# A change to a kernel

A Trainium2 kernel in Tile. Each change is traced through the code before it is run; then its result is given, and at the end why.

## The inputs

From the reference program:

~~~python
D_MODEL = 1024
BATCH = 1
SEQ = 2048
DEPTH = 2
CHUNK = 64
PLE_DIM = 256
N_A = DEPTH // 2
N_B = DEPTH - N_A
POOL_WINDOWS = (2, 4, 8, 16)
N_POOL_GROUPS = len(POOL_WINDOWS)
POOL_GROUP_DIM = D_MODEL // N_POOL_GROUPS
POOL_WMAX = max(POOL_WINDOWS)
SB_HEADS = 16
SB_HEAD_DIM = D_MODEL // SB_HEADS
SB_SCALE = SB_HEAD_DIM ** -0.5
Q_BLOCK = 128
EPS = 1e-6
kernel_name = "yoco_pool_stickbreaking_hybrid"
_drawn_inputs = setup_inputs
def setup_inputs(seed: int = 0) -> dict:
    key = jax.random.key(seed)
    ks = jax.random.split(key, 20)
    D, C = D_MODEL, POOL_GROUP_DIM
    f32 = jnp.float32
    def nrm(k, shape, fan_in, gain=1.0):
        return jax.random.normal(k, shape, f32) * (gain * fan_in ** -0.5)
    def gain(k, shape):
        return 1.0 + 0.05 * jax.random.normal(k, shape, f32)
    return {
        "x": jax.random.normal(ks[0], (BATCH, SEQ, D), f32),
        "p": jax.random.normal(ks[1], (DEPTH, BATCH, SEQ, PLE_DIM), f32),
        "a_norm": gain(ks[2], (N_A, D)),
        "a_w_in": nrm(ks[3], (N_A, D, 2 * D), D),
        "a_w_group": nrm(ks[4], (N_A, N_POOL_GROUPS, C, C), C),
        "a_scale": gain(ks[5], (N_A, D)),
        "a_w_out": nrm(ks[6], (N_A, D, D), D, 0.5),
        "kv_norm": gain(ks[7], (D,)),
        "w_kv": nrm(ks[8], (D, 2 * D), D),
        "k_norm": gain(ks[9], (SB_HEAD_DIM,)),
        "b_norm": gain(ks[10], (N_B, D)),
        "b_w_in": nrm(ks[11], (N_B, D, 2 * D), D),
        "b_q_norm": gain(ks[12], (N_B, SB_HEAD_DIM)),
        "b_w_out": nrm(ks[13], (N_B, D, D), D, 0.5),
        "ple_w": nrm(ks[14], (DEPTH, PLE_DIM, D), PLE_DIM, 0.5),
        "ple_gate_w": nrm(ks[15], (DEPTH, D, D), D),
    }
def setup_inputs(seed=0):
    import zlib
    import numpy as np
    out = dict(_drawn_inputs(seed))
    spreads = {}
    factors = {'a_norm': 3.169,
     'a_scale': 4.426,
     'kv_norm': 6.002,
     'k_norm': 8.0,
     'b_norm': 5.954,
     'b_q_norm': 8.0}
    for name, (base, spread) in spreads.items():
        noise = np.random.default_rng([zlib.crc32(name.encode()), seed]).standard_normal(out[name].shape)
        drawn = base * np.exp(spread * noise) if base else spread * noise
        out[name] = __import__('jax').numpy.asarray(drawn.astype(out[name].dtype))
    for name, factor in factors.items():
        out[name] = (out[name] * factor).astype(out[name].dtype)
    return out
~~~

## The kernel

This version passes the check below. Parts that the changes do not touch are left out, as marked.

~~~python
from contextlib import ExitStack
import concourse.bass as bass
import concourse.tile as tile
from concourse import mybir
from concourse._compat import with_exitstack
from concourse.masks import make_identity
F32 = mybir.dt.float32
F32R = mybir.dt.float32r
AF = mybir.ActivationFunctionType
ALU = mybir.AluOpType
AX = mybir.AxisListType
P = 128
D = 1024
S = 2048
KT = D // P
NH = 16
HD = 64
PLE = 256
W5 = 512
NSUB = S // W5
EPS = 1e-6
WIN = (2, 4, 8, 16)
HALO = 16
def f(ap):
    return ap.bitcast(F32)
@with_exitstack
def trunk_kernel(ctx, tc, x, p, a_norm, a_w_in, a_w_group, a_scale, a_w_out, kv_norm, w_kv,
                 k_norm, b_norm, b_w_in, b_q_norm, b_w_out, ple_w, ple_gate_w, out):
    nc = tc.nc
    V, A, G, T = nc.vector, nc.scalar, nc.gpsimd, nc.tensor
    cp = ctx.enter_context(tc.tile_pool(name="cp", bufs=1))
    dram = ctx.enter_context(tc.tile_pool(name="dram", bufs=1, space=bass.MemoryType.DRAM))
    ident = cp.tile([P, P], F32, name="ident")
    make_identity(nc, ident)
    ones = cp.tile([P, 1], F32, name="ones")
    V.memset(ones, 1.0)
    neghalf = cp.tile([P, 8], F32, name="neghalf")
    V.memset(neghalf, -0.5)
    rcnt = cp.tile([P, 4, HALO], F32, name="rcnt")
# ... lines 40 to 43 left out
    g_a = cp.tile([P, KT], F32, name="g_a")
    gains = cp.tile([P, 3 * KT], F32, name="gains")
    g_s, g_b, g_kv = (gains[:, i * KT : (i + 1) * KT] for i in range(3))
    gqk = cp.tile([P, 1], F32, name="gqk")
    qscale = cp.tile([P, NSUB * 4, NH], F32, name="qscale")
    r2all = cp.tile([P, NSUB, 4], F32, name="r2all")
    r2s = [r2all[:, s, :] for s in range(NSUB)]
    x2d = [[dram.tile([P, W5], F32, name=f"x2d{s}_{o}") for o in range(KT)] for s in range(NSUB)]
    x2p = [[dram.tile([P, 2, W5], F32, name=f"x2p{s}_{o}") for o in range(KT)] for s in range(NSUB)]
    zd = [[dram.tile([P, W5], F32, name=f"zd{s}_{o}") for o in range(KT)] for s in range(NSUB)]
    qd = [[dram.tile([P, 2, W5], F32, name=f"qd{s}_{m}") for m in range(NH // 2)] for s in range(NSUB)]
    kd = [[dram.tile([P, 2, W5], F32, name=f"kd{s}_{m}") for m in range(NH // 2)] for s in range(NSUB)]
    vd = [[dram.tile([8, P, 4, P], F32, name=f"vd{s}_{b}") for b in range(2)] for s in range(NSUB)]
    ve = [[dram.tile([4, W5], F32, name=f"ve{s}_{b}") for b in range(2)] for s in range(NSUB)]
    wod = [dram.tile([P, 2, 2, 4, P], F32, name=f"wod{o}") for o in range(KT)]
    wgd = [dram.tile([P, 2, 2, 4, P], F32, name=f"wgd{o}") for o in range(KT)]
    wzd = [dram.tile([P, 2, 2, 4, P], F32, name=f"wzd{o}") for o in range(KT)]
    wld = [dram.tile([P, 2, 2, P], F32, name=f"wld{o}") for o in range(KT)]
    wtd = {(kind, t, k): dram.tile([P, W5], F32, name=f"wt_{kind}{t}_{k}")
           for kind in "qkv" for t in (1, 2, 3, 4) for k in range(4)}
    def rsqrt_mean(out_ap, ss, n, pool, tag):
        w = ss.shape[-1]
        ms = pool.tile([P, w], F32, tag=tag + "ms", name="ms")
        G.tensor_scalar(out=ms, in0=ss, scalar1=1.0 / n, scalar2=EPS, op0=ALU.mult, op1=ALU.add)
        G.tensor_tensor(out=out_ap, in0=ms, in1=neghalf[:, 0:w], op=ALU.pow)
    state = {"w": 0, "first": True, "u": 0, "d": 0}
    split_once = {}
    def load_w(pools, src, kts, c0, n, gain=None, kept=None, stay=lambda ins: ins):
# ... lines 72 to 75 left out
        for k0 in range(0, kts, kk):
            state["u"] += 1
            pr = wpairs[state["u"] % 2].tile([P, 2, kk, n], F32R, tag="wpair", name="wpair")
# ... lines 79 to 82 left out
            raw = io.tile([P, kk, n], F32, tag="io", name="wraw")
# ... lines 84 to 94 left out
            if kept is not None:
                d = split_once[kept, c0, k0] = dram.tile([P, 2, kk, n], F32, name=f"{kept}_{c0}_{k0}")
                nc.sync.dma_start(out=d, in_=f(pr))
        return units
    def load_block(pools, src, base, gain, kind, block):
        wpairs = pools
        units = []
        for k in range(4):
            state["u"] += 1
            pr = wpairs[state["u"] % 2].tile([P, 2, 1, W5], F32R, tag="wpair", name="wpair")
            units.append(pr)
            raw = io.tile([P, W5], F32, tag="io", name="wraw")
            if block in (1, 2, 3, 4):
                nc.sync.dma_start(out=raw, in_=wtd[kind, block, k])
                A.copy(out=pr[:, 0, 0], in_=raw)
                state["w"] += 1
                (G if state["w"] % 2 else V).tensor_tensor(out=pr[:, 1, 0], in0=raw, in1=f(pr[:, 0, 0]),
                                                           op=ALU.subtract)
            else:
                row, half = {"11": (0, 0), "21": (4, 0), "22": (4, 1)}[block]
                col = base + (half ^ (kind == "v")) * W5
                nc.sync.dma_start(out=raw, in_=src[(row + k) * P : (row + k + 1) * P, col : col + W5])
                g = gain[:, row + k : row + k + 1]
                A.activation(out=pr[:, 0, 0], in_=raw, func=AF.Identity, scale=g)
                V.scalar_tensor_tensor(out=pr[:, 1, 0], in0=raw, scalar=g, in1=f(pr[:, 0, 0]),
                                       op0=ALU.mult, op1=ALU.subtract)
        return units
    def wst(units, kt, hl, c0, n=P):
        kk = units[0].shape[2]
        return units[kt // kk][:, hl, kt % kk, c0 : c0 + n]
    def product(pss_, units, acts, c0s, order=None, beside=(), begin=True, end=True):
        beside = iter(beside)
        order = order or range(len(acts))
        for kt in order:
            for ps, c0 in zip(pss_, c0s):
                T.matmul(ps, wst(units, kt, 0, c0), acts[kt][:, 0], start=(begin and kt == order[0]), stop=False)
                T.matmul(ps, wst(units, kt, 0, c0), acts[kt][:, 1], start=False, stop=False)
                T.matmul(ps, wst(units, kt, 1, c0), acts[kt][:, 0], start=False,
                         stop=(end and kt == order[-1]))
            next(beside, None)
        for _ in beside:
            pass
    io = ctx.enter_context(tc.tile_pool(name="io", bufs=10))
    act = ctx.enter_context(tc.tile_pool(name="act", bufs=22))
    wboth = ctx.enter_context(tc.tile_pool(name="wboth", bufs=6))
    psboth = ctx.enter_context(tc.tile_pool(name="psboth", bufs=2, space=bass.MemoryType.PSUM))
    def pair(nm):
        return act.tile([P, 2, W5], F32R, tag="act", name=nm)
    def load_q(c, h):
        qa = io.tile([P, W5], F32R, tag="io", name="qa")
        qb = io.tile([P, W5], F32R, tag="io", name="qb")
        rows = qd[c][h // 2][h % 2 * HD : (h % 2 + 1) * HD]
        for l in range(2):
            nc.sync.dma_start(out=f(qa)[l * HD : (l + 1) * HD], in_=rows[:, l])
            nc.sync.dma_start(out=f(qb)[(1 - l) * HD : (2 - l) * HD], in_=rows[:, l])
        return qa, qb
    def load_k(kc, h):
        kk = io.tile([P, W5], F32R, tag="io", name="kk")
        rows = kd[kc][h // 2][h % 2 * HD : (h % 2 + 1) * HD]
        for l in range(2):
            nc.sync.dma_start(out=f(kk)[l * HD : (l + 1) * HD], in_=rows[:, l])
        return kk
    def load_v(kc, h):
        vv = io.tile([P, 4, P], F32R, tag="io", name="vv")
        nc.sync.dma_start(out=f(vv), in_=vd[kc][h // 8][h % 8])
        return vv
    def stored(src):
        units = []
        for u in [src[:, 0], src[:, 1]] if len(src.shape) == 5 else [src]:
            pr = wboth.tile([P, 2, u.shape[2], P], F32R, tag="wpair", name="wpair")
            nc.sync.dma_start(out=f(pr), in_=u)
            units.append(pr)
        return units
    early = {"v": [], "s": []}
    with ExitStack() as st:
        wpair = st.enter_context(tc.tile_pool(name="wpair", bufs=6))
        wp = (wpair, wboth)
        t2 = st.enter_context(tc.tile_pool(name="t2", bufs=2))
        psd = st.enter_context(tc.tile_pool(name="psd", bufs=4, space=bass.MemoryType.PSUM))
        pst = st.enter_context(tc.tile_pool(name="pst", bufs=2, space=bass.MemoryType.PSUM))
        def dense():
            state["d"] += 1
            return (psd if state["d"] % 3 else psboth).tile([P, W5], F32, tag="psd", name="psd")
        def turned():
            return pst.tile([P, 4, P], F32, tag="pst", name="pst")
        def tmp(nm):
            return t2.tile([P, W5], F32, tag="tmp", name=nm, bufs=8)
        hp = st.enter_context(tc.tile_pool(name="hp", bufs=1))
        halo = [[hp.tile([P, HALO], F32, name=f"halo{o}_{i}") for i in range(2)] for o in range(KT)]
        for o in range(KT):
            V.memset(halo[o][0], 0.0)
        def bcast(r, nm, rb=None):
            ps = turned()
            for j in range(4):
                ins = T.transpose(ps[:, j, :], r[:, j : j + 1].to_broadcast([P, P]), ident)
                if j == 0:
                    tc.keep_in_program_order(ins)
            if rb is None:
                rb = t2.tile([P, W5], F32, tag="rb", name="rb" + nm, bufs=1)
            A.copy(out=rb, in_=ps.rearrange("q j t -> q (j t)"))
            return rb
        def split(pr, src, lo):
            A.copy(out=pr[:, 0], in_=src)
            lo.tensor_tensor(out=pr[:, 1], in0=src, in1=f(pr[:, 0]), op=ALU.subtract)
        late = []
        def settle():
            while late:
                late.pop(0)()
        chunk = [{"zs": {}, "m": {}, "fold": {}} for _ in range(NSUB)]
        def load_x(s, q):
            xs = chunk[s].setdefault("xs", [])
            xs.append([])
            for jp in range(2):
                xin = io.tile([P, 2, 2 * P], F32, tag="io", name="xin")
                t0 = s * W5 + jp * 2 * P
                ins = nc.sync.dma_start(
                    out=xin, in_=x[0, t0 : t0 + 2 * P, q * 2 * P : (q + 1) * 2 * P].rearrange("(j q) n -> q j n", q=P))
                if s:
                    tc.keep_in_program_order(ins)
                xs[q].append(xin)
        def prep(s):
            stay = (lambda ins: ins) if s else tc.keep_in_program_order
            xs, col = chunk[s]["xs"], chunk[s].setdefault("x", [])
            parts = t2.tile([P, 4, 4], F32, tag="parts", name="parts")
            def squares(q):
                for j in range(4):
                    stay(A.activation(out=tmp("junk")[:, 0 : 2 * P], in_=xs[q][j // 2][:, j % 2, :], func=AF.Square,
                                      accum_out=parts[:, q, j : j + 1]))
            def norm():
                r = t2.tile([P, 4], F32, tag="rx", name="rx")
                s2 = t2.tile([P, 2, 4], F32, tag="s2x", name="s2x")
                ss = t2.tile([P, 4], F32, tag="ssx", name="ssx")
                V.tensor_tensor(out=s2, in0=parts[:, 0:2], in1=parts[:, 2:4], op=ALU.add)
                V.tensor_tensor(out=ss, in0=s2[:, 0], in1=s2[:, 1], op=ALU.add)
                rsqrt_mean(r, ss, D, t2, "x")
                chunk[s]["r"] = r
# ... lines 231 to 252 left out
        def load_first(g):
            srcr = a_w_in[0].rearrange("(k q) n -> q k n", q=P)
            wz0["c0"] = D + g * 256
            for q in range(4):
                load_x(0, q)
                raw = (t2.tile([P, 2, 256], F32, tag="t4", name="wraw", bufs=3) if q < 3
                       else io.tile([P, 2, 256], F32, tag="io", name="wraw"))
                (nc.sync if q else nc.scalar).dma_start(out=raw, in_=srcr[:, 2 * q : 2 * q + 2, wz0["c0"] : wz0["c0"] + 256])
                wz0["raw"].append(raw)
        def first_weights(q):
            raw = wz0["raw"][q]
            state["u"] += 1
            pr = wp[state["u"] % 2].tile([P, 2, 2, 256], F32R, tag="wpair", name="wpair")
# ... lines 266 to 272 left out
            def store():
                d = split_once["wi", wz0["c0"], 2 * q] = dram.tile([P, 2, 2, 256], F32, name=f"wz0_{q}")
                nc.sync.dma_start(out=d, in_=f(pr))
# ... lines 276 to 281 left out
            def behind():
                for kt in range(KT):
                    next(lead, None)
                    if kt == 4:
                        wg.extend(load_w(wp, a_w_group[0, 3], 2, 0, 256, stay=tc.keep_in_program_order))
                    if kt > 2:
                        next(folded, None)
                    yield
                yield from folded
# ... lines 291 to 299 left out
                def load(raw=raw, p0=p0):
                    nc.sync.dma_start(
                        out=raw.rearrange("q e (k n) -> q (e k) n", k=2),
                        in_=a_w_in[0].rearrange("(k q) n -> q k n", q=P)[:, p0 : p0 + 4, g * 256 : (g + 1) * 256])
                load()
            return raws, wg
        def fold(g, raws, wg):
            units = chunk[0].setdefault("wu", {})[g] = []
            wts = []
            def across(i):
                pt = turned()
                for ct in range(2):
                    for e in range(2):
                        T.transpose(pt[:, 2 * ct + e, :], raws[i][:, e, ct * P : (ct + 1) * P], ident)
                wt = pair("wt")
                split(wt, pt.rearrange("q j t -> q (j t)"), V)
                wts.append(wt)
            def mapped(i):
# ... lines 318 to 327 left out
                pr = wp[state["u"] % 2].tile([P, 2, 2, 256], F32R, tag="wpair", name="wpair")
# ... lines 329 to 334 left out
                d = split_once["wi", g * 256, 2 * i] = dram.tile([P, 2, 2, 256], F32, name=f"wu_{g}_{i}")
# ... lines 336 to 364 left out
        def run_u(s, g, wu):
# ... lines 366 to 368 left out
            for k in range(2):
                o = 2 * g + k
                ub = t2.tile([P, HALO + W5], F32, tag="ub", name="ub", bufs=2)
# ... lines 372 to 375 left out
                while sh < win:
                    nx = t2.tile([P, HALO + W5], F32, tag="us", name="us", bufs=2)
# ... lines 378 to 384 left out
                if s == 0:
                    t0 = t2.tile([P, HALO], F32, tag="t0", name="t0")
# ... lines 387 to 393 left out
                else:
                    split(pr, po, V)
        def whole(prs, nm, place=None):
            ts = []
            for pr in prs:
                ts.append((place or tmp)(nm))
                G.tensor_tensor(out=ts[-1], in0=f(pr[:, 0]), in1=f(pr[:, 1]), op=ALU.add)
            return ts
# ... lines 402 to 416 left out
        def residual(s, ts, pss2):
            ck = chunk[s]
            for t, ps in zip(ts, pss2):
                V.tensor_tensor(out=t, in0=ps, in1=t, op=ALU.add)
            for t in ts:
                pr = pair("x1")
                split(pr, t, V)
                ck.setdefault("x1", []).append(pr)
        def fetch_p(s):
            chunk[s]["pin"] = pin = [io.tile([P, 2, PLE], F32, tag="io", name="pin") for _ in range(2)]
            for e in range(2):
                t0 = s * W5 + e * 2 * P
                nc.sync.dma_start(out=pin[e], in_=p[0, 0, t0 : t0 + 2 * P, :].rearrange("(j q) n -> q j n", q=P))
        def load_p(s):
            pin, col = chunk[s].pop("pin"), []
            for k in range(2):
                pt = turned()
                for j in range(4):
                    T.transpose(pt[:, j, :], pin[j // 2][:, j % 2, k * P : (k + 1) * P], ident)
                pr = pair("ple")
                split(pr, pt.rearrange("q j t -> q (j t)"), V)
                col.append(pr)
            chunk[s]["p"] = col
        def run_g(s, b, wg, wl):
# ... lines 441 to 445 left out
            def turning():
                for kt in range(KT):
                    if kt in (3, 6) and s % 2 == 0:
                        next(chunk[s]["nxt"], None)
                    yield
# ... lines 451 to 464 left out
            for k in range(2):
# ... lines 466 to 468 left out
                if o:
                    na = t2.tile([P, W5], F32, tag="acc", name="acc")
# ... lines 471 to 473 left out
        def norm2(s):
            ck = chunk[s]
            if "r2" not in ck:
                ps = turned()
                for j in range(4):
                    T.matmul(ps[:, 0, j : j + 1], ck["acc"][:, j * P : (j + 1) * P], ones, start=True, stop=True)
                ss = t2.tile([P, 4], F32, tag="ssx", name="ss2")
                A.copy(out=ss, in_=ps[:, 0, 0:4])
                rsqrt_mean(r2s[s], ss, D, t2, "x")
                ck["r2"] = r2s[s]
        def rj(s, j):
            return chunk[s]["r2"][:, j : j + 1]
        def out_tile(kind, s, b, j):
            if kind == "v" and s == NSUB - 1 and b:
                both = f(pair("vl"))
                chunk[s].setdefault("vl", {})[j] = both[:, 1]
                return both[:, 0]
            return t2.tile([P, W5], F32, tag="tmp", name="vr" if kind == "v" else "qs", bufs=8)
        couple = [{"banks": {}, "sums": {}, "next": {}} for _ in range(NSUB // 2)]
        clock, todo, lag = [0], [], []
        def later(k, fn):
            todo.append((clock[0] + k, fn))
        def tick():
            clock[0] += 1
            for item in [t for t in todo if t[0] <= clock[0]]:
                todo.remove(item)
                item[1]()
            if lag and lag[0][0] <= clock[0]:
                lag.pop(0)[1]()
        def load_left(e, name, ks):
            cp_ = couple[e // 2]
            for k in ks:
                pr = pair(name)
                src = x2p[e + 1][4 + k] if name == "a22" else x2p[e][k + (4 if name == "a12" else 0)]
                nc.sync.dma_start(out=f(pr), in_=src)
                cp_.setdefault(name, []).append(pr)
        def fetch(s, o):
            t = io.tile([P, W5], F32, tag="io", name="xsum")
            nc.sync.dma_start(out=t, in_=x2d[s][o])
            return t
        def put(e, name, t, lo):
            pr = pair(name)
            split(pr, t, lo)
            couple[e // 2].setdefault(name, []).append(pr)
        def sum12(e, k):
            a21, a22, a11 = fetch(e + 1, k), fetch(e + 1, 4 + k), fetch(e, k)
            G.tensor_tensor(out=a22, in0=a21, in1=a22, op=ALU.add)
            put(e, "s1", a22, V)
            V.tensor_tensor(out=a11, in0=a22, in1=a11, op=ALU.subtract)
            put(e, "s2", a11, G)
        def sum4(e, k):
            s2, a12 = couple[e // 2]["s2"][k], fetch(e, 4 + k)
            G.tensor_tensor(out=a12, in0=a12, in1=f(s2[:, 0]), op=ALU.subtract)
            V.tensor_tensor(out=a12, in0=a12, in1=f(s2[:, 1]), op=ALU.subtract)
            put(e, "s4", a12, G)
        def sum3(e, k):
            a11, a21 = fetch(e, k), fetch(e + 1, k)
            G.tensor_tensor(out=a11, in0=a11, in1=a21, op=ALU.subtract)
            put(e, "s3", a11, V)
        def run_block(e, kind, block, ws):
# ... lines 534 to 537 left out
            for i in range(4):
# ... lines 539 to 550 left out
                first, second = int(kind == "v"), int(kind != "v")
                if block == "11":
                    A.copy(out=sums[i], in_=ps)
                elif block == 2:
                    V.tensor_tensor(out=sums[i], in0=ps, in1=sums[i], op=ALU.add)
                elif block == 1:
                    V.tensor_tensor(out=nexts[i], in0=ps, in1=sums[i], op=ALU.add)
                elif block == "21":
                    final(kind, e, first, i, ps, None)
                elif block == "22":
                    final(kind, e, second, i, ps, sums[i])
                elif block == 3:
                    final(kind, e + 1, second, i, ps, nexts[i])
                else:
                    final(kind, e + 1, first, i, ps, sums[i])
                if kind != "q" and block in (3, 4) and i % 2 and "nxt" in chunk[e + 1]:
                    next(chunk[e + 1]["nxt"], None)
                tick()
        def final(kind, s, b, j, ps, more):
            t = out_tile(kind, s, b, j)
            r2 = r2s[s][:, j : j + 1]
            if kind == "v":
                if more is None:
                    A.activation(out=t, in_=ps, func=AF.Identity, scale=r2)
                else:
                    V.tensor_tensor(out=t, in0=ps, in1=more, op=ALU.add)
                    A.activation(out=t, in_=t, func=AF.Identity, scale=r2)
                later(1, lambda: values(s, b, j, t))
                return
            if more is None:
                A.copy(out=t, in_=ps)
            else:
                V.tensor_tensor(out=t, in0=ps, in1=more, op=ALU.add)
            keyed(s, kind, b, j, t, r2)
        def values(s, b, j, vr):
            last = s == NSUB - 1 and b
            queue = nc.sync if last else nc.scalar
            vrs, parts = chunk[s].setdefault(("vr", b), {}), chunk[s].setdefault(("vs", b), {})
            vr8 = vr.rearrange("q (h d) -> q h d", d=HD)
            if last:
                vs = chunk[s]["vl"][j]
            else:
                nth[0] += 1
                vs = t2.tile([P, W5], F32, tag=("qn", "ub", "us")[nth[0] % 3], name="vs", bufs=2)
            vrs[j], parts[j] = vr, vs
            queue.dma_start(out=ve[s][b][j : j + 1], in_=vr[P - 1 : P])
            def rows(stay=lambda ins: ins):
                for lo, hi in ((0, 112), (112, P - 1)):
                    stay(queue.dma_start(out=vs[lo + 1 : hi + 1], in_=vr[lo:hi]))
            def first(j, stay=lambda ins: ins):
                vs = parts[j]
                if j:
                    stay(queue.dma_start(out=vs[0:1], in_=vrs[j - 1][P - 1 : P]))
                elif s:
                    stay(queue.dma_start(out=vs[0:1], in_=ve[s - 1][b][3:4]))
                else:
                    V.memset(vs[0:1], 0.0)
            if last:
                early["s"].append((j, lambda: (rows(tc.keep_in_program_order), first(j, tc.keep_in_program_order))))
                early["v"].append((j, lambda: differences(s, b, j, vr8, vs.rearrange("q (h d) -> q h d", d=HD))))
                return
            rows()
            for i in (j, j + 1):
                if i in parts and (not i or i - 1 in vrs):
                    first(i)
                    both = [a[i].rearrange("q (h d) -> q h d", d=HD) for a in (vrs, parts)]
                    late.append(lambda i=i, both=both: differences(s, b, i, *both))
            while len(late) > 2:
                late.pop(0)()
        def differences(s, b, j, vr, vs):
            if s == NSUB - 1 and b:
                stay = tc.keep_in_program_order
                vv = pair("vv").rearrange("q e (g n) -> q (e g) n", n=2 * HD).rearrange("q h (e d) -> q h e d", d=HD)
            else:
                stay = lambda ins: ins
                vv = t2.tile([P, 8, 2, HD], F32R, tag="t4", name="vv", bufs=3)
            stay(G.tensor_tensor(out=vs, in0=vs, in1=vr, op=ALU.subtract))
            stay(A.copy(out=vv[:, :, 0, :], in_=vs))
            stay(V.tensor_tensor(out=vv[:, :, 1, :], in0=vs, in1=f(vv[:, :, 0, :]), op=ALU.subtract))
            stay(nc.sync.dma_start(
                out=vd[s][b][:, :, j, :].rearrange("h q n -> q h n"), in_=f(vv).rearrange("q h e d -> q h (e d)")))
        def keyed(s, kind, b, j, qs, scale):
            qs = qs.rearrange("q (h d) -> q h d", d=HD)
            sq = t2.tile([P, 8, HD], F32, tag="tmp", name="sqq", bufs=8)
            A.activation(out=sq, in_=qs, func=AF.Square, scale=scale)
            ss = t2.tile([P, 8], F32, tag="ssq", name="ssq", bufs=4)
            V.tensor_reduce(out=ss, in_=sq, op=ALU.add, axis=AX.X)
            rq = t2.tile([P, 8], F32, tag="rq", name="rq", bufs=6)
            rsqrt_mean(rq, ss, HD, t2, "q")
            if kind == "q":
                G.tensor_scalar(out=qscale[:, 4 * s + j, 8 * b : 8 * b + 8], in0=rq, scalar1=scale, scalar2=-1.0,
                                op0=ALU.mult, op1=ALU.mult)
                turn_heads(s, kind, b, j, qs)
                return
            G.tensor_scalar(out=rq, in0=rq, scalar1=scale, scalar2=None, op0=ALU.mult)
            later(4, lambda: normed(s, kind, b, j, qs, rq))
        nth = [0]
        def normed(s, kind, b, j, qs, rq):
            nth[0] += 1
            qn = t2.tile([P, 8, HD], F32, tag=("qn", "ub", "us")[nth[0] % 3], name="qn", bufs=2)
            wide = rq.unsqueeze(2).to_broadcast([P, 8, HD])
            tc.keep_in_program_order(V.tensor_tensor(out=qn, in0=qs, in1=wide, op=ALU.mult))
            turn_heads(s, kind, b, j, qn)
        def turn_heads(s, kind, b, j, rows_j):
            rows = chunk[s].setdefault((kind, b), {})
            rows[j] = rows_j
            if j % 2 == 0:
                return
            def finish(m):
                pt = turned()
                for i in range(4):
                    ins = T.transpose(
                        pt[:, i, :],
                        rows[j - 1 + i % 2][:, 2 * (m + i // 2) : 2 * (m + i // 2) + 2, :].rearrange("q h d -> q (h d)"),
                        ident)
                    if i == 0:
                        tc.keep_in_program_order(ins)
                pt = pt.rearrange("q j t -> q (j t)")
                hl = t2.tile([P, 2, W5], F32R, tag="t4", name="hl", bufs=3)
                if kind == "k":
                    split(hl, pt, V)
                else:
                    A.activation(out=hl[:, 0], in_=pt, func=AF.Identity, scale=gqk)
                    V.scalar_tensor_tensor(out=hl[:, 1], in0=pt, scalar=gqk, in1=f(hl[:, 0]),
                                           op0=ALU.mult, op1=ALU.subtract)
                dst = kd if kind == "k" else qd
                for e in range(2):
                    nc.sync.dma_start(out=dst[s][4 * b + m + e][:, :, (j - 1) * P : (j + 1) * P],
                                      in_=f(hl)[:, :, e * 2 * P : (e + 1) * 2 * P])
            for m in (0, 2):
                lag.append((clock[0] + 2, lambda m=m: finish(m)))
        def turn_rows(dst, rows):
            n = rows.shape[0]
            pt = turned()
            T.transpose(pt[:, 0, :n], rows, ident[:n, :n])
            return A.copy(out=dst, in_=pt[:, 0, :n])
        def load_gains(vs, dst):
            rows = t2.tile([len(vs) * KT, P], F32, tag="grow", name="grow", bufs=1)
            for i, v in enumerate(vs):
                (nc.scalar if state["first"] else nc.sync).dma_start(
                    out=rows[i * KT : (i + 1) * KT], in_=v.rearrange("(k q) -> k q", q=P))
            return turn_rows(dst, rows)
        def load_head_gains():
            rows = t2.tile([2, P], F32, tag="hrow", name="hrow", bufs=1)
            for i, v in enumerate((k_norm, b_q_norm[0])):
                for e in range(2):
                    nc.sync.dma_start(out=rows[i : i + 1, e * HD : (e + 1) * HD], in_=v.rearrange("(o d) -> o d", o=1))
            gs = t2.tile([P, 2], F32, tag="gs", name="gs", bufs=1)
            turn_rows(gs, rows)
            V.scalar_tensor_tensor(out=gqk, in0=gs[:, 1:2], scalar=HD ** -0.5, in1=gs[:, 0:1],
                                   op0=ALU.mult, op1=ALU.mult)
        steps = []
        for s in range(NSUB):
            for g in (3, 2, 1, 0):
                def load(g=g, s=s, z=0):
                    if not s and z and g < 3:
                        chunk[0]["fold"][g] = load_fold(g)
                    if not s and not z:
                        return (None,)
                    return (load_w(wp, a_w_in[0], KT, z * D + g * 256, 256, g_a, "wi"),)
# ... lines 711 to 721 left out
            for blocks in (("11", "21"), (2,), (1, "22"), (3, 4)):
                for kind, wsrc, base, gain in (("q", b_w_in[0], 0, g_b), ("k", w_kv, 0, g_kv), ("v", w_kv, D, g_kv)):
                    for block in blocks:
                        def load(wsrc=wsrc, base=base, gain=gain, kind=kind, block=block):
                            return (load_block(wp, wsrc, base, gain, kind, block),)
                        steps.append((load, lambda *w, e=s - 1, kind=kind, block=block: run_block(e, kind, block, *w)))
        def combine(kind, src, base, gain, k):
            half = []
            for row in (k, 4 + k):
                raw = f(t2.tile([P, 2, W5], F32R, tag="t4", name="craw", bufs=3))
                nc.sync.dma_start(out=raw.rearrange("q e n -> q (e n)"), in_=src[row * P : (row + 1) * P, base : base + D])
                g = gain[:, row : row + 1]
                A.activation(out=raw, in_=raw, func=AF.Identity, scale=g)
                half.append(raw)
            (b11, b12), (b21, b22) = ((h[:, kind == "v"], h[:, kind != "v"]) for h in half)
            t3, t2_ = tmp("ct3"), tmp("ct2")
            G.tensor_tensor(out=t3, in0=b22, in1=b12, op=ALU.subtract)
            G.tensor_tensor(out=b12, in0=b12, in1=b11, op=ALU.subtract)
# ... lines 740 to 743 left out
        def keep(src, kts, k0, o, dst, gain=None):
            raw = io.tile([P, kts, P], F32, tag="io", name="kraw")
            nc.sync.dma_start(out=raw, in_=src.rearrange("(k q) n -> q k n", q=P)[:, k0 : k0 + kts, o * P : (o + 1) * P])
            pr = t2.tile([P, 2, kts, P], F32R, tag="t4", name="kpair", bufs=3)
            if gain is None:
                split(pr, raw, G)
            else:
                for j in range(kts):
                    g = gain[:, k0 + j : k0 + j + 1]
                    A.activation(out=pr[:, 0, j], in_=raw[:, j], func=AF.Identity, scale=g)
                    V.scalar_tensor_tensor(out=pr[:, 1, j], in0=raw[:, j], scalar=g, in1=f(pr[:, 0, j]),
                                           op0=ALU.mult, op1=ALU.subtract)
            nc.sync.dma_start(out=dst, in_=f(pr))
        kept = []
        for o in range(KT):
            for i in range(2):
                kept.append(lambda o=o, i=i: keep(b_w_in[0], 4, 4 * i, 8 + o, wzd[o][:, i], g_b))
                kept.append(lambda o=o, i=i: keep(b_w_out[0], 4, 4 * i, o, wod[o][:, i]))
                kept.append(lambda o=o, i=i: keep(ple_gate_w[1], 4, 4 * i, o, wgd[o][:, i]))
            kept.append(lambda o=o: keep(ple_w[1], 2, 0, o, wld[o]))
        combos = [lambda kind=kind, src=src, base=base, gain=gain, k=k: combine(kind, src, base, gain, k)
                  for kind, src, base, gain in (("q", b_w_in[0], 0, g_b), ("k", w_kv, 0, g_kv), ("v", w_kv, D, g_kv))
                  for k in range(4)]
        aside = {}
        for i, combo in enumerate(combos):
            aside[i // 4 and 1, 8 + (i % 4 if i < 4 else i - 4)] = [combo]
        places = [(1, 16 + i) for i in range(1, 21)] + [(s, i) for s in (2, 3) for i in (8, 9, 9, 10, 10, 11, 11, 12, 13, 14)]
        places += [(3, 16 + i) for i in range(1, 17)]
        for place, fn in zip(places, kept):
            aside.setdefault(place, []).append(fn)
        assert len(places) == len(kept)
        turned_gain = load_gains([a_norm[0]], g_a)
        load_first(3)
        chunk[0]["fold"][3] = load_fold(3)
        tc.keep_in_program_order(turned_gain)
        state["first"] = False
        ready = [(None,)]
        place = [(s, n) for s in range(NSUB) for n in range(37 if s % 2 else 16)]
        for i, (_, run) in enumerate(steps):
            s, step = place[i]
            n = step - 16
            if step == 10:
                fetch_p(s)
# ... lines 787 to 802 left out
            if s == NSUB - 1 and n in (18, 19, 20):
                for o in (2 * n - 36, 2 * n - 35):
                    pr = pair("xz")
                    nc.sync.dma_start(out=f(pr), in_=x2p[s][o])
                    chunk[s].setdefault("xz", []).append(pr)
            if s % 2:
                quarter = n - 15
            else:
                quarter = step - 11
            if s + 1 < NSUB and 0 <= quarter < 4:
                load_x(s + 1, quarter)
                if "nxt" not in chunk[s]:
                    chunk[s]["nxt"] = prep(s + 1)
            ahead_of = 3 if step >= 14 and s % 2 else 2
            while len(ready) < ahead_of and i + len(ready) < len(steps):
                ready.append(steps[i + len(ready)][0]())
            if i + 1 == len(steps):
                early["q"] = load_q(NSUB - 1, 0)
                lag.append((clock[0], lambda: early.update(k=[load_k(NSUB - 1, 0), load_k(NSUB - 2, 0)])))
                early["w"] = stored(wzd[0])
            run(*ready.pop(0))
            if not i:
                load_gains([a_scale[0], b_norm[0], kv_norm], gains)
                load_head_gains()
            if n == 1 or s % 2 and not step:
                norm2(s - (not step))
            for fn in aside.pop((s, step), []):
                fn()
        assert not aside
        while todo or lag:
            tick()
        early["v"] = [fn for _, fn in sorted(early["v"], key=lambda a: a[0])]
        early["s"] = [fn for _, fn in sorted(early["s"], key=lambda a: a[0])]
        settle()
    with ExitStack() as st:
        kap = st.enter_context(tc.tile_pool(name="kap", bufs=1))
        ppool = st.enter_context(tc.tile_pool(name="ppool", bufs=12))
        t2 = st.enter_context(tc.tile_pool(name="s2", bufs=2))
        psa = st.enter_context(tc.tile_pool(name="psa", bufs=2, space=bass.MemoryType.PSUM))
        pso = st.enter_context(tc.tile_pool(name="pso", bufs=2, space=bass.MemoryType.PSUM))
        psl = st.enter_context(tc.tile_pool(name="psl", bufs=2, space=bass.MemoryType.PSUM))
        NK = 4
        kaps = [kap.tile([P, W5], F32, name=f"kap{i}") for i in range(NK)]
        zeros = kap.tile([P, 1], F32, name="zeros")
        V.memset(zeros, 0.0)
        ahead = kap.tile([P, W5], F32, name="ahead")
# ... lines 849 to 853 left out
        def soon(k, fn):
            if tail[0]:
                fn()
                return lambda: None
            item = (now[0] + k, len(due), fn)
            due.append(item)
            def force():
                if item in due:
                    due.remove(item)
                    fn()
            return force
        def settle(n=None):
            while due and (n is None or min(due, key=lambda d: d[0])[0] <= n):
                item = min(due, key=lambda d: d[0])
                due.remove(item)
                item[2]()
        def stay(ins):
            return ins if tail[0] else tc.keep_in_program_order(ins)
        def load_ends(c):
            raw = t2.tile([8, W5], F32, tag="tmp", name="ends", bufs=4)
            for b in range(2):
                nc.sync.dma_start(out=raw[4 * b : 4 * b + 4], in_=ve[c][b])
            def turned():
                pt = psa.tile([P, 4, 8], F32, tag="psa", name="psae")
                for m in range(4):
                    T.transpose(pt[:, m, :], raw[:, m * P : (m + 1) * P], ident[0:8, 0:8])
                en = t2.tile([P, NH // 2, 4], F32, tag="en", name="en")
                A.copy(out=en.rearrange("q (b m) j -> q m b j", b=2), in_=pt.rearrange("q m (b j) -> q m b j", b=2))
                ends[c] = en
            return turned
        def front(st, j):
            w = (j + 1) * P if st["diag"] else W5
            r0 = W5 - w
            ps = psl.tile([P, W5], F32, tag="psl", name="psl")
# ... lines 888 to 894 left out
            def scan():
                pp = ppool.tile([P, W5], F32, tag="pp", name="pp")
                if st["diag"]:
                    V.tensor_tensor_scan(out=pp[:, r0:][:, ::-1], data0=kp[:, r0:][:, ::-1],
                                         data1=ahead[:, r0:][:, ::-1], initial=1.0, op0=ALU.mult, op1=ALU.max)
                else:
                    V.tensor_tensor_scan(out=pp[:, ::-1], data0=kp[:, ::-1], data1=zeros.to_broadcast([P, W5]),
                                         initial=st["carry"][j], op0=ALU.mult, op1=ALU.add)
                st["carry"][j] = pp[:, r0 : r0 + 1]
                st["a"].append((pp, r0))
            return scan
        def turn(st, kt):
            j0 = kt if st["diag"] else 0
            pt = psa.tile([P, W5], F32, tag="psa", name="psa")
            for j in range(j0, 4):
                pp, r0 = st["a"][j]
                T.transpose(pt[:, j * P : (j + 1) * P], pp[:, r0 + kt * P : r0 + (kt + 1) * P], ident)
            at = pair("at")
            cs = slice(j0 * P, W5)
            A.copy(out=at[:, 0, cs], in_=pt[:, cs])
            V.tensor_tensor(out=at[:, 1, cs], in0=pt[:, cs], in1=f(at[:, 0, cs]), op=ALU.subtract)
            st["at"][kt] = at
        def gather(st, kt):
            cs = slice((kt if st["diag"] else 0) * P, W5)
            if st["diag"] and kt == 0:
                st["o"].append(pso.tile([P, W5], F32, tag="pso", name="pso"))
# ... lines 921 to 923 left out
            if st["last"] and kt == 3:
                half, os, c, h2 = st["h"] % 2, st["os"], st["c"], st["h"] // 2
                mine, other = slice(half * HD, (half + 1) * HD), slice((1 - half) * HD, (2 - half) * HD)
                def gated():
                    zt = t2.tile([P, W5], F32, tag="zt", name="zt", bufs=1)
                    nc.sync.dma_start(out=zt, in_=zd[c][h2])
                    for j in range(4):
                        js = slice(j * P, (j + 1) * P)
                        stay(A.activation(out=os[:, js], in_=os[:, js], func=AF.Identity,
                                          bias=ends[c][:, h2, j : j + 1]))
                    G.tensor_tensor(out=os, in0=os, in1=zt, op=ALU.mult)
# ... lines 935 to 939 left out
        def dense():
            if tail[0] and tail[0] % 4:
                tail[0] += 1
                return psl.tile([P, W5], F32, tag="psl", name="psdt")
            if tail[0]:
                tail[0] += 1
            return psboth.tile([P, W5], F32, tag="psd", name="psd")
        def piecewise(ps, units, acts, c0):
            n = len(acts)
            for kt in range(n):
                T.matmul(ps, wst(units, kt, 0, c0), acts[kt][:, 0], start=(kt == 0), stop=False)
                yield
                T.matmul(ps, wst(units, kt, 0, c0), acts[kt][:, 1], start=False, stop=False)
                yield
                T.matmul(ps, wst(units, kt, 1, c0), acts[kt][:, 0], start=False, stop=(kt == n - 1))
                yield
        def pair_up(c):
            if len(ogs[c]) < len(outs[c]):
                os = outs[c][len(ogs[c])]
                pr = pair("og")
                stay(A.copy(out=pr[:, 0], in_=os))
                soon(1, lambda: V.tensor_tensor(out=pr[:, 1], in0=os, in1=f(pr[:, 0]), op=ALU.subtract))
                ogs[c].append(pr)
        def gate_z(c):
# ... lines 964 to 968 left out
            ps = (psl if "w" in early else psa).tile([P, 4, P], F32, tag="psl" if "w" in early else "psa", name="psar")
            for j in range(4):
                T.transpose(ps[:, j, :], r2s[c][:, j : j + 1].to_broadcast([P, P]), ident)
            rb = kap.tile([P, W5], F32, tag="rb", name="rb")
            A.copy(out=rb, in_=ps.rearrange("q j t -> q (j t)"))
            for o in range(KT):
# ... lines 975 to 977 left out
                zr = t2.tile([P, W5], F32, tag="tmp", name="zr", bufs=4)
                V.tensor_tensor(out=zr, in0=ps, in1=rb, op=ALU.mult)
                def silu(o=o, zr=zr):
                    sg = t2.tile([P, W5], F32, tag="tmp", name="sgz", bufs=4)
                    stay(A.activation(out=sg, in_=zr, func=AF.Sigmoid))
                    G.tensor_tensor(out=zr, in0=zr, in1=sg, op=ALU.mult)
                    nc.sync.dma_start(out=zd[c][o], in_=zr)
# ... lines 985 to 987 left out
        POSTZ = 8 * 24
        POST = 8 * 24 + 8 * 31 + 2
        def post(c):
            pin = t2.tile([P, 4, PLE], F32, tag="pin", name="pin", bufs=1)
# ... lines 992 to 996 left out
            for o in range(KT):
                wo = stored(wod[o])
                xr = t2.tile([P, W5], F32, tag="tmp", name="xr", bufs=4)
# ... lines 1000 to 1004 left out
                def halves(pr=pr, xr=xr):
                    stay(A.copy(out=pr[:, 0], in_=xr))
                    G.tensor_tensor(out=pr[:, 1], in0=xr, in1=f(pr[:, 0]), op=ALU.subtract)
# ... lines 1008 to 1010 left out
            for k in range(2):
                pt = psa.tile([P, W5], F32, tag="psa", name="psap")
# ... lines 1013 to 1021 left out
            for o in range(KT):
# ... lines 1023 to 1026 left out
                sg = t2.tile([P, W5], F32, tag="tmp", name="sg", bufs=4)
# ... lines 1028 to 1034 left out
                def finish(o=o, sg=sg, summed=summed):
                    summed()
                    pt = psa.tile([P, 4, P], F32, tag="psa", name="psao")
                    for j in range(4):
                        T.transpose(pt[:, j, :], sg[:, j * P : (j + 1) * P], ident)
                    ot = t2.tile([P, 4, P], F32, tag="ot", name="ot", bufs=1)
                    A.copy(out=ot, in_=pt)
                    nc.sync.dma_start(
                        out=out[0, c * W5 : (c + 1) * W5, o * P : (o + 1) * P].rearrange("(t q) n -> q t n", q=P),
                        in_=ot)
# ... lines 1045 to 1052 left out
        def beside(c):
            if c < NSUB - 1:
                yield from post(c + 1)
                return
            for cz in range(c, -1, -1):
                yield from gate_z(cz)
        outs = {c: [] for c in range(NSUB)}
        ogs = {c: [] for c in range(NSUB)}
        slots = []
# ... lines 1062 to 1066 left out
        LAG_T, LAG_G = 6, 8
        AHEAD = 4
# ... lines 1069 to 1071 left out
        def begin(i):
            c, h, kc = slots[i]
            if kc == c:
                if h == 1:
                    early["ends"] = load_ends(c)
                os = head["os"] if h % 2 else t2.tile([P, W5], F32, tag="os", name="os", bufs=9)
                head.clear()
                head.update(q=early.pop("q", None) or load_q(c, h), carry=[None] * 4, o=[], os=os)
            kk = early["k"].pop(0) if early["k"] else load_k(kc, h)
            active[i] = dict(head, c=c, h=h, k=kk, v=load_v(kc, h), diag=kc == c, last=kc == 0, a=[], at={})
# ... lines 1082 to 1123 left out
        for _ in filler:
            settle()
        tail[0] = 1
        for _ in post(0):
            pass
_INS = ['x', 'p', 'a_norm', 'a_w_in', 'a_w_group', 'a_scale', 'a_w_out', 'kv_norm', 'w_kv', 'k_norm',
        'b_norm', 'b_w_in', 'b_q_norm', 'b_w_out', 'ple_w', 'ple_gate_w']
_OUTS = [((1, 2048, 1024), 'float32')]
def kernel(**inputs):
# ... lines 1133 to 1139 left out
    for name in _INS:
        a = _np.ascontiguousarray(inputs[name])
        arrays[f"in_{name}_dram"] = a
        args.append(nc.dram_tensor(f"in_{name}_dram", a.shape, _mybir.dt.from_np(a.dtype), kind="ExternalInput").ap())
    for i, (shape, dtype) in enumerate(_OUTS):
        dt = _mybir.dt.from_np(_np.dtype(dtype))
        args.append(nc.dram_tensor(f"out_{i}_dram", shape, dt, kind="ExternalOutput").ap())
# ... lines 1147 to 1152 left out
~~~

## The check

Each version is built for the chip and then run in the instruction-level simulator with its race detector on. The run must end, and the outputs must be finite and agree with the reference within bounds. A version can fail by a data race, a semaphore race, a deadlock, NaN or inf, wrong values, a read of memory that it has not written, or a refusal by the build. The simulator fills memory that was never written with NaN and refuses most reads of bytes that still belong to an earlier tile. Tile gives a tile its slot at its first write; tiles of one tag take their slots in the order in which the code first writes them, while other ready work may be reordered; a deadlock over slots is found when the kernel is built. The race detector takes semaphore waits and drains, with what follows from them, as order. Queue order serves between TensorE's matmuls and transposes, except in the row-tile case below; on another engine it does not order a compute instruction's write after an earlier compute instruction's read, whatever the distance. It also counts as data races, when nothing orders them, two engines on one PSUM bank and 32-partition quadrant, reads included; two matmuls from different row tiles of one tiling mode into one bank and quadrant; and two Pool instructions in which different Q7 cores both read or both write the same 16 partitions, the cores being counted from each operand's start partition. A wait on an engine's compute instruction covers its earlier compute instructions. Most reads of SBUF or PSUM bytes last written under another tensor's name are refused, padding included.

## Change 1, to the kernel above

~~~diff
--- before.py
+++ after.py
@@ -178,7 +178,7 @@
         def turned():
             return pst.tile([P, 4, P], F32, tag="pst", name="pst")
         def tmp(nm):
-            return t2.tile([P, W5], F32, tag="tmp", name=nm, bufs=8)
+            return t2.tile([P, W5], F32, tag="tmp", name=nm, bufs=10)
         hp = st.enter_context(tc.tile_pool(name="hp", bufs=1))
         halo = [[hp.tile([P, HALO], F32, name=f"halo{o}_{i}") for i in range(2)] for o in range(KT)]
         for o in range(KT):
@@ -488,7 +488,12 @@
                 both = f(pair("vl"))
                 chunk[s].setdefault("vl", {})[j] = both[:, 1]
                 return both[:, 0]
-            return t2.tile([P, W5], F32, tag="tmp", name="vr" if kind == "v" else "qs", bufs=8)
+            return cell("vr" if kind == "v" else "qs")
+        def cell(nm):
+            nth[0] += 1
+            tag = ("tmp", "tmp", "ub", "tmp", "tmp", "us", "tmp")[nth[0] % 7]
+            return t2.tile([P, W5], F32, tag=tag, name=nm, bufs=10 if tag == "tmp" else 2)
+        nth = [0]
         couple = [{"banks": {}, "sums": {}, "next": {}} for _ in range(NSUB // 2)]
         clock, todo, lag = [0], [], []
         def later(k, fn):
@@ -563,7 +568,7 @@
                     final(kind, e + 1, second, i, ps, nexts[i])
                 else:
                     final(kind, e + 1, first, i, ps, sums[i])
-                if kind != "q" and block in (3, 4) and i % 2 and "nxt" in chunk[e + 1]:
+                if kind != "k" and block in (3, 4) and i % 2 and "nxt" in chunk[e + 1]:
                     next(chunk[e + 1]["nxt"], None)
                 tick()
         def final(kind, s, b, j, ps, more):
@@ -590,8 +595,7 @@
             if last:
                 vs = chunk[s]["vl"][j]
             else:
-                nth[0] += 1
-                vs = t2.tile([P, W5], F32, tag=("qn", "ub", "us")[nth[0] % 3], name="vs", bufs=2)
+                vs = cell("vs")
             vrs[j], parts[j] = vr, vs
             queue.dma_start(out=ve[s][b][j : j + 1], in_=vr[P - 1 : P])
             def rows(stay=lambda ins: ins):
@@ -631,11 +635,11 @@
                 out=vd[s][b][:, :, j, :].rearrange("h q n -> q h n"), in_=f(vv).rearrange("q h e d -> q h (e d)")))
         def keyed(s, kind, b, j, qs, scale):
             qs = qs.rearrange("q (h d) -> q h d", d=HD)
-            sq = t2.tile([P, 8, HD], F32, tag="tmp", name="sqq", bufs=8)
+            sq = cell("sqq").rearrange("q (h d) -> q h d", d=HD)
             A.activation(out=sq, in_=qs, func=AF.Square, scale=scale)
-            ss = t2.tile([P, 8], F32, tag="ssq", name="ssq", bufs=4)
+            ss = t2.tile([P, 8], F32, tag="ssq", name="ssq", bufs=8)
             V.tensor_reduce(out=ss, in_=sq, op=ALU.add, axis=AX.X)
-            rq = t2.tile([P, 8], F32, tag="rq", name="rq", bufs=6)
+            rq = t2.tile([P, 8], F32, tag="rq", name="rq", bufs=10)
             rsqrt_mean(rq, ss, HD, t2, "q")
             if kind == "q":
                 G.tensor_scalar(out=qscale[:, 4 * s + j, 8 * b : 8 * b + 8], in0=rq, scalar1=scale, scalar2=-1.0,
@@ -643,14 +647,11 @@
                 turn_heads(s, kind, b, j, qs)
                 return
             G.tensor_scalar(out=rq, in0=rq, scalar1=scale, scalar2=None, op0=ALU.mult)
-            later(4, lambda: normed(s, kind, b, j, qs, rq))
-        nth = [0]
-        def normed(s, kind, b, j, qs, rq):
-            nth[0] += 1
-            qn = t2.tile([P, 8, HD], F32, tag=("qn", "ub", "us")[nth[0] % 3], name="qn", bufs=2)
-            wide = rq.unsqueeze(2).to_broadcast([P, 8, HD])
-            tc.keep_in_program_order(V.tensor_tensor(out=qn, in0=qs, in1=wide, op=ALU.mult))
-            turn_heads(s, kind, b, j, qn)
+            def normed():
+                wide = rq.unsqueeze(2).to_broadcast([P, 8, HD])
+                tc.keep_in_program_order(V.tensor_tensor(out=qs, in0=qs, in1=wide, op=ALU.mult))
+                turn_heads(s, kind, b, j, qs)
+            later(6, normed)
         def turn_heads(s, kind, b, j, rows_j):
             rows = chunk[s].setdefault((kind, b), {})
             rows[j] = rows_j
@@ -677,6 +678,11 @@
                 for e in range(2):
                     nc.sync.dma_start(out=dst[s][4 * b + m + e][:, :, (j - 1) * P : (j + 1) * P],
                                       in_=f(hl)[:, :, e * 2 * P : (e + 1) * 2 * P])
+                if s == NSUB - 1 and not b and j == 3 and not m:
+                    if kind == "q":
+                        early["q"] = load_q(s, 0)
+                    else:
+                        early["k"] = [load_k(s, 0), load_k(s - 1, 0)]
             for m in (0, 2):
                 lag.append((clock[0] + 2, lambda m=m: finish(m)))
         def turn_rows(dst, rows):
@@ -720,7 +726,7 @@
             if s % 2 == 0:
                 continue
             for blocks in (("11", "21"), (2,), (1, "22"), (3, 4)):
-                for kind, wsrc, base, gain in (("q", b_w_in[0], 0, g_b), ("k", w_kv, 0, g_kv), ("v", w_kv, D, g_kv)):
+                for kind, wsrc, base, gain in (("k", w_kv, 0, g_kv), ("q", b_w_in[0], 0, g_b), ("v", w_kv, D, g_kv)):
                     for block in blocks:
                         def load(wsrc=wsrc, base=base, gain=gain, kind=kind, block=block):
                             return (load_block(wp, wsrc, base, gain, kind, block),)
@@ -766,7 +772,7 @@
                   for k in range(4)]
         aside = {}
         for i, combo in enumerate(combos):
-            aside[i // 4 and 1, 8 + (i % 4 if i < 4 else i - 4)] = [combo]
+            aside[i // 6, (8, 9, 10, 12, 13, 14)[i % 6]] = [combo]
         places = [(1, 16 + i) for i in range(1, 21)] + [(s, i) for s in (2, 3) for i in (8, 9, 9, 10, 10, 11, 11, 12, 13, 14)]
         places += [(3, 16 + i) for i in range(1, 17)]
         for place, fn in zip(places, kept):
@@ -817,14 +823,12 @@
             while len(ready) < ahead_of and i + len(ready) < len(steps):
                 ready.append(steps[i + len(ready)][0]())
             if i + 1 == len(steps):
-                early["q"] = load_q(NSUB - 1, 0)
-                lag.append((clock[0], lambda: early.update(k=[load_k(NSUB - 1, 0), load_k(NSUB - 2, 0)])))
                 early["w"] = stored(wzd[0])
             run(*ready.pop(0))
             if not i:
                 load_gains([a_scale[0], b_norm[0], kv_norm], gains)
                 load_head_gains()
-            if n == 1 or s % 2 and not step:
+            if n == 8 or s % 2 and not step:
                 norm2(s - (not step))
             for fn in aside.pop((s, step), []):
                 fn()
~~~

### Trace

1. Hunks in order.
- `tmp`: tag "tmp" of pool `t2` goes from 8 to 10 slots of 2048 bytes per partition.
- `out_tile` calls the new `cell`, which rotates over tags "tmp", "ub", "us"; `nth` moves up.
- `run_block`: the `nxt` advance runs for kinds q and v instead of k and v.
- `values`: `vs` comes from `cell`.
- `keyed`: `sq` from `cell`; "ssq" 4 to 8 slots, "rq" 6 to 10.
- `normed` multiplies `qs` in place, 6 ticks late; tag "qn" disappears.
- `finish`: the early `load_q` and `load_k` move here (tag "io", reading `qd`, `kd`).
- Kind order becomes k, q, v.
- `aside`: combos are placed anew.
- The early loads leave the last step.
- `norm2` is called at `n == 8` instead of `n == 1`; it writes `r2s[s]` through `pst`.

2. Step numbering. An odd chunk has 37 steps, so 21 block steps. The groups give 6 + 3 + 6 + 6 = 21, which matches. The first 16 steps are 0 to 15, so block steps have `n = step - 16` from 0 to 20. New order:
- n=0 k11, 1 k21, 2 q11, 3 q21, 4 v11, 5 v21
- n=6 k2, 7 q2, 8 v2
- n=9 k1, 10 k22, 11 q1, 12 q22, 13 v1, 14 v22
- n=15 k3, 16 k4, 17 q3, 18 q4, 19 v3, 20 v4

3. Is `r2s` written before it is read? `final` takes `r2 = r2s[s][:, j : j + 1]`. Blocks "21" and "22" call `final(kind, e, ...)` with e = s − 1. That chunk's `r2s` is written by `norm2(s - (not step))` at step 0 of the odd chunk, a clause left unchanged. Blocks 3 and 4 call `final(kind, e + 1, ...)`, first at n=15. `norm2(s)` at n=8 is traced before that, so the printed readers are covered. `rj` reads `chunk[s]["r2"]`; no printed line calls it. The head of `run_block` is left out. `ck["acc"]` is now held until n=8. Its tag "acc" is next allocated in `run_g` of the following chunk, which is traced later, so the longer hold blocks nothing.

4. Combos. `i // 6` and `(8, 9, 10, 12, 13, 14)[i % 6]` give: q0 to q3 at (0,8), (0,9), (0,10), (0,12); k0, k1 at (0,13), (0,14); k2, k3 at (1,8), (1,9); v0 to v3 at (1,10), (1,12), (1,13), (1,14). The keys are distinct and all exist in `place`. The gains come from `load_gains` after i=0, before (0,8). `load_block` reads `wtd[kind, block, k]` only for blocks 1 to 4, first k2 at n=6 (step 22), loaded two steps ahead, at step 20. All combos are traced by step 14. Loads for "11" and "21" read `src` directly. Covered.

5. SBUF in `t2`. "tmp" gains 2 × 2048 = 4096 bytes; "qn" loses 2 × 2048 = 4096. "ub" and "us" stay sized by `HALO + W5` = 2112 bytes. "ssq" and "rq" gain 4 × 32 bytes each, or 4 × 128 if padded. Growth is at most about 1 KiB; the total cannot be formed with lines left out. Every printed "tmp" allocation in this pool now says `bufs=10`; "ub" and "us" say 2, as in `run_u`.

6. In-place `normed`. `V.tensor_tensor(out=qs, in0=qs, in1=wide)` reads and writes the same elements. The earlier reader `A.activation(out=sq, in_=qs)` feeds `ss` and `rq`, which the multiply needs, so the write follows that read by data dependence. Both SBUF inputs start at partition 0, which avoids the hang that the Trainium skill, "VectorE: DVE Perf Modes", describes for inputs in different quadrants.

7. Early loads. Condition: `s == 3`, `b == 0`, `j == 3`, `m == 0`. For q and k, `first` = 0, so b=0 of chunk 3 is block 4: k4 at n=16, q4 at n=18. Head 0 reads `qd[3][0]` and `kd[3][0]`, index `4*b + m + e` = 0. The j=1 `finish(0)` writes columns 0:256, the j=3 one columns 256:512. `lag` is FIFO, so both stores are traced before the load. `kd[2][0]` is written from k21 at n=1. All bytes are written under the same name first, and Tile orders the DRAM tile accesses.

8. Timing of those loads. With clock c at the start of n=16, i=3 runs at c+3, `normed` at c+9 (n=18), `finish` at c+11 or a little later since one `lag` item pops per tick. The two `kk` tiles are thus taken around n=18 to 19. q4's i=3 is in n=18, but with one `lag` item popped per tick `qa`, `qb` follow only in n=20. These four "io" tiles have no reader until the attention phase.

9. Slot pressure on "io" (10 slots). Six remain. Before that point, `load_block` for v4 (n=20) is traced at n=18 with `ahead_of` 3, four `wraw` tiles, each freed by its copy and subtract once its `wpair` has a slot. `keep` ends at (3, 32), n=16. `load_x` is off for s=3. The calls of `sum12`, `sum4` and `sum3` sit in left-out lines; `sum12` needs three at once. Six slots serve that, and the attention phase already started with these four held.

10. Slot pressure in `cell`. Suspicion: a long-lived tile in a two-slot tag. Per 7 allocations, "ub" and "us" get one each, so a third allocation on the tag comes 14 allocations after the first. In k and q blocks each tick allocates two tiles (`qs`, `sq`), so 14 allocations take 7 ticks. A k `qs` with even j lives: one tick until j+1, 6 until `normed`, 2 until `finish(0)`, one more for `finish(2)`: 10 ticks at least. The run n=15 to 18 (k3, k4, q3, q4) allocates two per tick for 16 ticks without a break.

11. Following it. Take a `qs` X in "ub" at tick t during k3 or k4. Allocation +7 is a `sq` (odd offset), which frees early, once its reduce ends. Allocation +14 is a `qs`; the tag has two slots, one held by X and one by the freed `sq`, and slots come from a free pool, so it takes the free one. Allocation +21 is a `sq` at t+10.5 and needs X or the +14 tile released. X's last reader is `finish(2)` at t+10 for even j, t+9 for odd j, plus `lag` backlog. Backlog exists: k4's finishes are queued from c+7 and c+9, while q3 (ticks c+4 to c+7) queues at c+5 and c+7, four items per block, one pop per tick. k items can slip up to four ticks.

12. Does the slip close a cycle? If the `sq` write on ScalarE waits, `finish` needs `T.transpose` into `pst` and reads only `rows`. The release of X needs only those transposes. The first carries `keep_in_program_order`, so it queues behind earlier traced TensorE work, which needs PSUM banks freed by `A.copy` or `V.tensor_tensor` into new `cell` tiles. A blocked `sq` does not hold a bank, and other ready work may be reordered; later tiles of the same tag wait, the next being 3.5 ticks on.

13. "tmp". Live k tiles: up to 10 or more `qs` plus `sq`, five sevenths in "tmp", about 8. `sums` and `nexts` are allocated in left-out lines of `run_block`; their tag is not shown. `combine` uses two more only before step 15. Ten slots is tight but is not shown to be exceeded.

14. Forecast. Data order closes in steps 3, 4, 6 and 7. No fault is certain from the printed lines. The riskiest new item is slot holding in "tmp", "ub" and "us" during n=15 to 18, a possible build-time deadlock, eased by the `nth[0] % 7` spacing and `bufs=10`; a space refusal ranks second. A pass is the likelier result.

Verdict before the run: it passes the check (chance of passing: 57 in 100).

### Result

The version deadlocked.

~~~text
DeadlockException: Deadlock detected!
Tile sqq_12423 (needed by I-12424, InstActivation from kernel.py::639) is waiting for a slot of tag 'ub' of pool 't2' (bufs=2); all of that tag's slots are held by qs_12325, vs_12195.
Tile wpair_12962 (needed by I-12963, InstDMACopy from kernel.py::165) is waiting for a slot of tag 'wpair' (without tag= or offset=, a tile's tag is its name) of pool 'wboth' (bufs=6); all of that tag's slots are held by wpair_12366, wpair_12376, wpair_12487, wpair_12497, wpair_12651, wpair_12661.
Tile psd_12880 (needed by I-12881, InstMatmult from kernel.py::549) is waiting for a slot of tag 'psd' (without tag= or offset=, a tile's tag is its name) of pool 'psd' (bufs=4); all of that tag's slots are held by psd_12507, psd_12542, psd_12612, psd_12808.
If the tiles on a line above must be live at the same time, raise bufs= for their tag or give some of them another tag.
  line 1151, in kernel: with _tile.TileContext(nc) as tc:
~~~

## Trying a fix

The message has `sqq_12423` waiting for tag "ub" (`bufs=2`), held by `qs_12325` and `vs_12195`. The `wpair` and `psd` lines are likely downstream of it. Only steps 10 to 12's `qs` hold was weighed, not the `vs`. `values` leaves two `differences` in `late`, and printed block lines pop them only in a later `values`. Likely place: `vs` of v22 (n=14, j=2), `qs` seven `cell` calls on (k3, j=2), `sqq` seven further (k4, j=1), three ticks after that `qs`. `normed` comes at the sixth tick and needs its predecessors, while `late` waits for v3 at n=19. `vs = cell("vs")` beside long-lived `qs` set it off. The deferred readers must be issued before `keyed` takes more cells; draining there also covers "us" and "tmp" without enlarging SBUF.

~~~diff
--- before.py
+++ after.py
@@ -635,4 +635,5 @@
                 out=vd[s][b][:, :, j, :].rearrange("h q n -> q h n"), in_=f(vv).rearrange("q h e d -> q h (e d)")))
         def keyed(s, kind, b, j, qs, scale):
+            settle()
             qs = qs.rearrange("q (h d) -> q h d", d=HD)
             sq = cell("sqq").rearrange("q (h d) -> q h d", d=HD)
~~~

With `late` empty before the first k3 `sq`, each `vs` of v22 can be released and "ub" keeps one slot beside a held `qs`. No space is added. The remaining risk is the `lag` backlog: a k4 `qs` can last 14 ticks, past the third later allocation of its tag at ten. That waiter is a q `sq` or a v3 `vs`, which those transposes do not need. "tmp" stays tight, and left-out uses of `late` are unknown. A pass is somewhat likelier. Chance of passing: 62 in 100.

The patched version passed the check.

The pass confirms that issuing the waiting `differences` at the head of `keyed` breaks the cycle; the patched version was not run on a chip. It cures the fault and keeps every hunk of the change. What it gives up is the deferral of those `differences` past the k and q blocks. The forecast backlog in `lag` closed no cycle. That the `wpair` and `psd` waits lie downstream was not tested alone.

## Why change 1 failed

A slot is released only after its tile's last use, so a use parked in a Python list, and thus traced late, can hold it against code traced earlier when that use has to wait, by data, by the slot order of its own tiles or by `keep_in_program_order`, for work that needs the blocked tile. Here the parked `differences` also copies into a `vv` of tag "t4", and tiles of one tag are first written in code order. Issued only in v3, that `vv` likely waits behind the `hl` tiles of the k3 `finish` calls, which need the multiply in `normed`. The `late` lines also stand in the first kernel, where `qs` and `sq` took slots of "tmp" only and could not meet a waiting `vs` in a two-slot tag. There `qn` did share the two-slot tags with `vs`, and that version passed.

On a chip. The build stops while the instructions are being ordered, so no program exists and nothing reaches a chip.

The trace in hindsight. Step 11 went wrong: "the tag has two slots, one held by X and one by the freed `sq`". It assumed that both slots were free on entry to n=15. No step followed the life of `vs` or `vr`, although step 1 listed that `vs` comes from `cell`. With one slot already taken, the +7 allocation blocks, not the +21 one.

Running `nth` by hand would have shown it. With eight `cell` calls per finishing block and j in order, for s=3 `nth[0] % 7` equals 2 at 142 (`vs`, v22, j=2), 149 (`qs`, k3, j=2) and 156 (`sq`, k4, j=1).

Step 12 is also false: "The release of X needs only those transposes". For kind k the multiply in `normed` must run first, on VectorE. It is under `keep_in_program_order`, likely behind the `V.tensor_reduce` that reads the blocked `sq`.

Step 14 named the right tags and window but called the spacing an easing. Its second fault, a space refusal, did not appear in the patched version, which keeps `bufs=10` for "tmp".

To carry over. When a change rotates tiles of different lifetimes over a two-slot tag, run the counter with real numbers and list every tile still live at each allocation, including those whose last use waits in a deferred list such as `late`. Then check whether the releasing instruction has to wait, by data, by the slot order of its own tiles or by `keep_in_program_order`, for work that needs the blocked tile.
